# A change to a kernel

A Trainium2 kernel in Tile. Each change is traced through the code before it is run; then its result is given, and at the end why.

## The inputs

From the reference program:

~~~python
D_MODEL = 2048
BATCH = 1
SEQ = 256
DEPTH = 1
HEAD_DIM = 64
N_FOX_HEADS = 16
N_DIL_HEADS = 16
FOX_WIDTH = N_FOX_HEADS * HEAD_DIM
DIL_WIDTH = N_DIL_HEADS * HEAD_DIM
MIX_WIDTH = FOX_WIDTH + DIL_WIDTH
ROPE_THETA = 500000.0
ROPE_DIM = HEAD_DIM // 4
DILATED_PAIRS = ((128, 1), (512, 4), (2048, 16))
Q_BLOCK = 128
PEER_HEADS = 8
PEER_N_KEYS = 128
PEER_N_EXPERTS = PEER_N_KEYS * PEER_N_KEYS
PEER_KEY_DIM = 256
PEER_HALF = PEER_KEY_DIM // 2
PEER_TOPK = 16
PEER_TOKEN_BLOCK = 128
RMS_EPS = 1e-6
IN_COLS = 3 * FOX_WIDTH + N_FOX_HEADS + 3 * DIL_WIDTH
PLE_DIM = 256
D_CONV = D_MODEL // 2
CONV_K = 3
D_REC = D_MODEL // 2
HG_HEAD_DIM = 128
HG_HEADS = D_REC // HG_HEAD_DIM
HG_VDIM = D_REC // HG_HEADS
CHUNK = 64
EPS = 1e-6
LB_FLOOR = 1e-30
IN_SPLITS = [D_CONV, D_CONV, D_CONV, D_CONV,
             D_REC, D_REC, D_REC, D_REC,
             D_MODEL, D_MODEL]
IN_COLS_2 = sum(IN_SPLITS)
_drawn_inputs = setup_inputs
def setup_inputs(seed=0):
    out = dict(first_inputs(seed))
    for name, value in second_inputs(seed + 1).items():
        if name != "x":
            out[name + "_2"] = value
    return out
def setup_inputs(seed=0):
    import zlib
    import numpy as np
    out = dict(_drawn_inputs(seed))
    spreads = {}
    factors = {'fox_out_gain': 4.857,
     'dil_out_gain': 4.738,
     'ffn_norm_gain': 8.0,
     'final_norm_gain': 2.694,
     'norm_mix_g_2': 4.107,
     'hg_norm_g_2': 64.0,
     'ple_norm_g_2': 64.0,
     'final_norm_g_2': 7.724,
     'p_2': 8.0,
     'w_ple_gate_2': 8.0,
     'w_ple_proj_2': 8.0}
    for name, (base, spread) in spreads.items():
        noise = np.random.default_rng([zlib.crc32(name.encode()), seed]).standard_normal(out[name].shape)
        drawn = base * np.exp(spread * noise) if base else spread * noise
        out[name] = __import__('jax').numpy.asarray(drawn.astype(out[name].dtype))
    for name, factor in factors.items():
        out[name] = (out[name] * factor).astype(out[name].dtype)
    return out
~~~

## The kernel

This version passes the check below. Parts that the changes do not touch are left out, as marked.

~~~python
from collections import deque
from contextlib import ExitStack
import concourse.act_sets as act_sets
import concourse.bass as bass
import concourse.tile as tile
from concourse import mybir
from concourse._compat import with_exitstack
F32 = mybir.dt.float32
F32R = mybir.dt.float32r
BF16 = mybir.dt.bfloat16
I32 = mybir.dt.int32
U8 = mybir.dt.uint8
U32 = mybir.dt.uint32
AF = mybir.ActivationFunctionType
OP = mybir.AluOpType
AX = mybir.AxisListType
PSUM = bass.MemoryType.PSUM
DRAM = bass.MemoryType.DRAM
D = 2048
T = 256
EPS = 1e-6
HL = 5
# ... lines 23 to 29 stand in the diff
class Ctx:
    pass
class Stream:
    def __init__(self, k, units):
        self.k, self.units = k, units
        self.raw, self.w, self.done, self.i = {}, {}, 0, 0
    def _half(self, parts=1):
        nc, k = self.k.nc, self.k
        u, i = divmod(self.done, 2)
        if u >= len(self.units):
            return
        self.done += 1
        ap, n = self.units[u]
        if i == 0:
            self.raw = k.p_raw.tile([128, 2080], F32, name="raw", tag="raw")
            for j in range(parts):
                s = slice(j * n // parts, (j + 1) * n // parts)
                nc.sync.dma_start(self.raw[:, s], ap[:, s])
        m = n // 2
        hl = k.p_hl.tile([128, 2, 1040], F32R, name="whl", tag="whl")
        hi, lo, r = hl[:, 0, :m], hl[:, 1, :m], self.raw[:, i * m:(i + 1) * m]
        for s in (slice(0, m // 2), slice(m // 2, m)) if parts > 1 else (slice(0, m),):
            nc.scalar.copy(hi[:, s], r[:, s])
            nc.vector.tensor_sub(lo[:, s], r[:, s], hi[:, s].bitcast(F32))
        self.w.setdefault(u, []).append((hi, lo))
    def next(self):
# ... lines 56 to 58 left out
        return self.w.pop(self.i - 1)
# ... lines 60 to 62 left out
def fm(k, acc, w, act, k0=0, nk=16, part=None):
    ah, al = act
    part = part or (0, nk)
    for j in range(*part):
        hi, lo = w[(j + k0) // 8]
        f = slice((j + k0) % 8 * 128, ((j + k0) % 8 + 1) * 128)
# ... lines 69 to 74 left out
def tm(k, accs, halves, act, kb, first, last, nk=2, n=512, off=0, pitch=None, final=True, toks=(0, 1)):
    ah, al = act
    pitch = pitch or n
    for i, (hi, lo) in enumerate(halves):
        for j in range(nk):
            m = slice(off + j * pitch, off + j * pitch + n)
            kk = kb + i * nk + j
            st, sp = first and i + j == 0, last and i == len(halves) - 1 and j == nk - 1
            for t in toks:
                ts = slice(t * 128, (t + 1) * 128)
# ... lines 85 to 89 left out
def rsqrt(k, out, x, eng=None):
# ... lines 91 to 93 left out
    i = k.p_sm.tile([128, 8], I32, name="rs_i", tag="rs_i")[:, :n]
    a = k.p_sm.tile([128, 8], F32, name="rs_a", tag="rs_a")[:, :n]
    nc.vector.tensor_scalar(i, x.bitcast(I32), 1, None, op0=OP.logical_shift_right)
    nc.vector.tensor_scalar(out.bitcast(I32), i, -1.0, float(0x5F3759DF), op0=OP.mult, op1=OP.add)
    for _ in range(3):
        eng.tensor_mul(a, out, out)
        if eng is nc.vector:
            eng.scalar_tensor_tensor(a, a, -0.5, x, op0=OP.mult, op1=OP.mult)
            eng.scalar_tensor_tensor(out, a, 1.5, out, op0=OP.add, op1=OP.mult)
        else:
            eng.tensor_mul(a, a, x)
            eng.tensor_scalar(a, a, -0.5, 1.5, op0=OP.mult, op1=OP.add)
            eng.tensor_mul(out, out, a)
def bank(k, tag):
    return k.p_ps.tile([128, 512], F32, name=tag, tag=tag)
def exp_ln(k):
    i = [t.name for t in act_sets.SETS].index("natural_log_exp_and_others")
    k.nc.scalar.add_instruction(mybir.InstLoadActFuncSet(
        name=k.nc.get_next_instruction_name(), engine=mybir.EngineType.Activation, ins=[], outs=[],
        act_func_set_id=i))
def after(k, n, f):
    k.due.setdefault(k.tick + n, []).append(f)
def pump(k, n=1):
    for _ in range(n):
        k.tick += 1
        for f in k.due.pop(k.tick, ()):
# ... lines 120 to 125 stand in the diff
def diags(k, r):
    dgs = [k.p_sm.tile([128, 128], F32, name="diag", tag="diag") for t in range(2)]
    for t in range(2):
        k.nc.vector.tensor_scalar_mul(dgs[t], k.ident, r[:, t:t + 1])
    return dgs
def row_bc(k, out, r):
    nc = k.nc
    ps = bank(k, "bg")
    for t, dg in enumerate(r if isinstance(r, list) else diags(k, r)):
        nc.tensor.matmul(ps[:, t * 128:(t + 1) * 128], k.ones, dg, start=True, stop=True)
    nc.vector.tensor_copy(out, ps[:, :256])
def split(k, hi, lo, src, gain=None):
    nc = k.nc
    if gain is None:
        nc.scalar.copy(hi, src)
        nc.vector.tensor_sub(lo, src, hi.bitcast(F32))
    else:
        nc.scalar.mul(hi, src, gain)
        nc.vector.scalar_tensor_tensor(lo, src, gain, hi.bitcast(F32), op0=OP.mult, op1=OP.subtract)
def chunk_T(k, c, gains):
    nc = k.nc
    ah, al = k.act
    for q in range(2):
        ps = bank(k, "bg")
        for e in range(2):
            f = c * 512 + (q * 2 + e) * 128
            for t in range(2):
                nc.tensor.transpose(ps[:, e * 256 + t * 128:e * 256 + (t + 1) * 128],
                                    k.h[:, t, f:f + 128], k.ident)
        for e in range(2):
            kk = c * 4 + q * 2 + e
            split(k, ah[:, kk, :], al[:, kk, :], ps[:, e * 256:(e + 1) * 256], gains[:, kk:kk + 1])
def sumsq_chunk(k, ss, c, toks=(0, 1)):
    nc = k.nc
    for t in toks:
        j = k.p_sm.tile([128, 512], BF16, name="junk", tag="junk", bufs=1)
        s = k.h[:, t, c * 512:(c + 1) * 512]
        nc.scalar.activation(j, s, AF.Square, accum_out=ss[:, t, c:c + 1])
def mean_eps(k, out, ss, n):
    nc = k.nc
    nc.vector.tensor_reduce(out, ss, axis=AX.X, op=OP.add)
    nc.vector.tensor_scalar(out, out, 1.0 / n, EPS, op0=OP.mult, op1=OP.add)
# ... lines 168 to 175 left out
def attention(k, bias, qT, kT, v, mask, on_pair):
    nc = k.nc
    E, ET, OTp = {}, {}, {}
    def s1(h):
        g, e = h // 2, (h % 2) * 64
        ps = bank(k, "bg")
        if bias:
            for i in range(2):
                nc.tensor.matmul(ps[:, :384], bias[1][:, h:h + 1].to_broadcast([16, 128]), bias[0][:, i, :],
                                 start=i == 0, stop=False)
        for t in range(2):
            o = ps[:, :128] if t == 0 else ps[:, 128:384]
            n = 128 * (t + 1)
            nc.tensor.matmul(o, qT[e:e + 64, g, t * 128:(t + 1) * 128], kT[e:e + 64, g, :n],
# ... lines 190 to 192 left out
        for t in range(2):
            s = slice(0, 128) if t == 0 else slice(128, 384)
            nc.vector.tensor_tensor_reduce(lg[:, s], ps[:, s], mask[:, s], 1.0, BIG, op0=OP.add,
                                           op1=OP.min, accum_out=st[:, t:t + 1])
        for t in range(2):
            s = slice(0, 128) if t == 0 else slice(128, 384)
            nc.scalar.activation(lg[:, s], lg[:, s], AF.Exp, bias=st[:, t:t + 1], scale=-1.0,
                                 accum_out=st[:, 2 + t:3 + t])
        nc.vector.reciprocal(st[:, 4:6], st[:, 2:4])
        for t in range(2):
            s = slice(0, 128) if t == 0 else slice(128, 384)
            nc.vector.tensor_scalar_mul(lg[:, s], lg[:, s], st[:, 4 + t:5 + t])
        E[h] = lg
    def s3(h):
        ps = bank(k, "bg")
        e = E.pop(h)
        for b in range(3):
            nc.tensor.transpose(ps[:, b * 128:(b + 1) * 128], e[:, b * 128:(b + 1) * 128], k.ident)
        et = k.p_at.tile([128, 384], F32, name="et", tag="et")
        nc.scalar.copy(et, ps[:, :384])
        ET[h] = et
    def s4(h):
        g, e = h // 2, (h % 2) * 64
        et = ET.pop(h)
        if h % 2 == 0:
            OTp[g] = bank(k, "bg")
# ... lines 219 to 222 left out
        if h % 2:
            on_pair(g, OTp.pop(g))
# ... lines 225 to 232 left out
def phase_attn(k, A):
    nc, st = k.nc, k.stream
    with ExitStack() as ctx:
        p1 = ctx.enter_context(k.tc.tile_pool(name="p1", bufs=1))
        k.p_at = ctx.enter_context(k.tc.tile_pool(name="p_at", bufs=2))
# ... lines 238 to 244 left out
        def x_split(j0, j1):
            for j in range(j0, j1):
                split(k, ah[:, j, :], al[:, j, :], xg[j // 8][:, j % 8, :], k.gn[:, G_ATT + j:G_ATT + j + 1])
# ... lines 248 to 270 left out
        for c in range(2):
            accs = [[bank(k, ("acc", "bg")[c]) for t in range(2)] for s in range(2)]
            for q in range(4):
# ... lines 274 to 280 left out
                if c == 1 and q == 0:
                    nc.scalar.dma_start(fb, A["fb"].to_broadcast([128, 16]))
                    nc.scalar.dma_start(k.cst, A["cst"])
# ... lines 284 to 295 left out
            fv_acc.append(accs)
            if c == 0:
                continue
            for c in range(2):
                for s in range(2):
                    o = c * 520 + s * 260
                    n = min(260, 1024 - o)
                    for t in range(2):
                        acc = fv_acc[c][s][t]
                        nc.scalar.mul(fv[:, t, o:o + n], acc[:, :n], r[:, t:t + 1])
                        if n < 260:
                            nc.vector.scalar_tensor_tensor(zf[:, t, :], acc[:, n:260], r[:, t:t + 1],
                                                           fb, op0=OP.mult, op1=OP.add)
        fz_b = p1.tile([128, 32], F32, name="fz_b")
        def forget():
# ... lines 311 to 313 left out
            nc.vector.scalar_tensor_tensor(a, z, -1.0, z, op0=OP.mult, op1=OP.min)
            nc.scalar.activation(a, a, AF.Exp)
# ... lines 316 to 318 left out
        def forget_sum():
            b = fz_b
            ps = bank(k, "bg")
# ... lines 322 to 324 left out
            nc.scalar.copy(id16, k.ident[:16, :16])
            for o, n in ((0, 128), (128, 256)):
                split(k, cT[:, 0, o:o + n], cT[:, 1, o:o + n], ps[:16, :n])
        k.bg.extend((forget, forget_sum))
# ... lines 329 to 331 left out
        def on_pair(o, sq, goff):
            def f(g, ps):
                split(k, o[0][:, g, :], o[1][:, g, :], ps[:, :256], k.gn[:, goff + g:goff + g + 1])
# ... lines 335 to 341 left out
        for dst, sc in ((fkT, 1.0), (fqT, -0.125)):
            if dst is fqT:
                drain(k)
                k.bg.extend(attention(k, (cT, id16), fqT, fkT, fv, msk[:, M_F:M_F + 384], on_pair(oF, sqF, G_FOX)))
            for g in range(8):
                w = st.next()
                acc = bank(k, "acc")[:, :256]
                fm(k, acc, w, k.act)
                if dst is fkT and g == 0:
                    row_bc(k, Rb, dgs)
                nc.vector.scalar_tensor_tensor(dst[:, g, :], acc, sc, Rb, op0=OP.mult, op1=OP.mult)
                if dst is fkT or g:
                    pump(k)
        cosv = msk[:, M_COS:M_COS + 16].rearrange("p (t f) -> p t f", t=2)
        sinv = msk[:, M_SIN:M_SIN + 16].rearrange("p (t f) -> p t f", t=2)
        for s in range(3):
            for c in range(2):
# ... lines 359 to 364 stand in the diff
                        k.bg.extend(attention(k, None, dqT, dkT, dv, msk[:, M_D:M_D + 384],
                                              on_pair(oD, sqD, G_DIL)))
                    if q < 3:
                        pump(k)
                if s == 2:
                    for t in range(2):
                        nc.scalar.mul(dv[:, t, c * 512:(c + 1) * 512], accs[t], r[:, t:t + 1])
                    pump(k)
                    continue
                rp = k.p_at.tile([128, 2, 512], F32, name="rp", tag="rp", bufs=1)
                for t in range(2):
                    nc.scalar.mul(rp[:, t, :], accs[t], r[:, t:t + 1])
                for t in range(2):
                    hv = rp[:, t, :].rearrange("p (h e) -> p h e", e=64)
                    x1, x2 = hv[:, :, 0:8], hv[:, :, 8:16]
                    cb = cosv[:, t, None, :].to_broadcast([128, 8, 8])
                    sb = sinv[:, t, None, :].to_broadcast([128, 8, 8])
# ... lines 382 to 388 left out
                pump(k)
                def rope_T(rp=rp, c=c, dst=dkT if s == 1 else dqT, sc=1.0 if s == 1 else -0.125):
                    for q in range(2):
                        ps = bank(k, "bg")
                        for e in range(2):
                            for t in range(2):
                                nc.tensor.transpose(ps[:, e * 256 + t * 128:e * 256 + (t + 1) * 128],
                                                    rp[:, t, (q * 2 + e) * 128:(q * 2 + e + 1) * 128], k.ident)
                        nc.scalar.mul(dst[:, c * 4 + q * 2:c * 4 + q * 2 + 2, :].rearrange("p g t -> p (g t)"), ps, sc)
                k.bg.appendleft(rope_T)
        def rms_feat(sq, nm):
            ps = bank(k, "bg")
# ... lines 401 to 404 left out
            nc.vector.tensor_scalar(m, ps[:, :2], 1.0 / 1024, EPS, op0=OP.mult, op1=OP.add)
            o = p1.tile([128, 2], F32, name=nm)
# ... lines 407 to 409 left out
        for half in range(2):
            if half:
                drain(k)
# ... lines 413 to 416 left out
            for c in range(4):
                accs = [bank(k, "acc") for t in range(2)]
                for q in range(2):
                    tm(k, accs, st.next(), o, q * 4, q == 0, q == 1)
                    pump(k, 2)
                for t in range(2):
                    hv = k.h[:, t, c * 512:(c + 1) * 512]
                    nc.vector.scalar_tensor_tensor(hv, accs[t], rr[:, t:t + 1], hv, op0=OP.mult, op1=OP.add)
                if half:
                    sumsq_chunk(k, k.ss, c)
                    k.bg.append(lambda c=c: chunk_T(k, c, k.gn[:, G_FFN:G_FFN + 16]))
def units_peer(A):
    u = [(A["w_pq"][g], 2048) for g in range(16)]
    u += [(A["down"][i], 2048) for i in range(NE)]
    u += [(A["up"][i], 2048) for i in range(NE)]
    return u
# ... lines 433 to 439 stand in the diff
        keys = [pp.tile([128, 8, 128], F32, name="keys", tag="ght%d" % i) for i in range(2)]
        for i in range(2):
# ... lines 442 to 452 stand in the diff
            for t in range(2):
                nc.tensor.matmul(ps[:, t * 128:(t + 1) * 128], qT[:, t * 128:(t + 1) * 128],
                                 keys[g // 8][:, g % 8, :], start=True, stop=True)
            for t in range(2):
                nc.scalar.mul(sct[t][:, g, :], ps[:, t * 128:(t + 1) * 128], r[:, t:t + 1])
        def top16(vals, idx, s, n, between=()):
            between = list(between) + [None] * 5
            w = pw.tile([128, 256], F32, name="tk", tag="tk")[:, :n]
            for f, g in zip((lambda: nc.vector.max(vals[:, 0:8], s),
                             lambda: nc.vector.match_replace(w, vals[:, 0:8], s, -3.0e38),
                             lambda: nc.vector.max_index(idx[:, 0:8], vals[:, 0:8], s),
                             lambda: nc.vector.max(vals[:, 8:16], w),
# ... lines 465 to 468 left out
        def topk(t, h):
            m = {}
            def a(p, between=()):
                if p == 0:
                    m["v"] = pw.tile([128, 2, 16], F32, name="vals", tag="vals")
                    m["i"] = pw.tile([128, 2, 16], U32, name="idx", tag="idx")
                    m["xf"] = pw.tile([128, 2, 16], F32, name="xf", tag="xf")
                top16(m["v"][:, p, :], m["i"][:, p, :], sct[t][:, 2 * h + p, :], 128, between)
                if p == 1:
                    m["cand"] = pw.tile([128, 16, 16], F32, name="cand", tag="cand")
                    nc.gpsimd.tensor_add(m["cand"], m["v"][:, 0, :, None].to_broadcast([128, 16, 16]),
                                         m["v"][:, 1, None, :].to_broadcast([128, 16, 16]))
                    nc.gpsimd.tensor_copy(m["xf"], m["i"])
            def b():
                ci = pw.tile([128, 16], U32, name="ci", tag="ci")
                top16(tv[:, t, h, :], ci, m["cand"].rearrange("p a b -> p (a b)"), 256)
                ab = pw.tile([128, 2, 16], U32, name="ab", tag="ab")
                m["ab"] = pw.tile([128, 2, 16], F32, name="abf", tag="abf")
                nc.vector.tensor_scalar(ab[:, 0, :], ci, 4, None, op0=OP.logical_shift_right)
                nc.vector.tensor_scalar(ab[:, 1, :], ci, 15, None, op0=OP.bitwise_and)
                nc.gpsimd.tensor_copy(m["ab"], ab)
            def c(p):
                o = (i1, i2)[p]
                oh = pw.tile([128, 16, 16], F32, name="oh", tag="oh")
                nc.vector.tensor_tensor(oh, m["ab"][:, p, :, None].to_broadcast([128, 16, 16]),
                                        i16[:, None, :].to_broadcast([128, 16, 16]), op=OP.is_equal)
                nc.gpsimd.tensor_mul(oh, oh, m["xf"][:, p, None, :].to_broadcast([128, 16, 16]))
# ... lines 496 to 504 stand in the diff
                        yield lambda a=a, p=p, c=prev: a(p, (None, (lambda: c(p)) if c else None))
                    yield b
                    prev = c
            yield lambda: prev(0)
# ... lines 509 to 573 stand in the diff
            if g == 0:
                fm(k, acc, w, k.act, part=(0, 12))
                drain(k)
                fm(k, acc, w, k.act, part=(12, 16))
            else:
                fm(k, acc, w, k.act)
            if g == 1:
                ms = k.p_sm.tile([128, 2], F32, name="ms", tag="ms")
                mean_eps(k, ms, k.ss, D)
                rsqrt(k, r, ms)
            if g == 4:
# ... lines 585 to 616 stand in the diff
            w = st.next()
            acc = bank(k, "acc")[:, :256]
            fm(k, acc, w, k.act)
            if i % 4 == 0:
                gh = pw.tile([128, 4, 256], F32, name="ghs", tag="ghs")
            z = pw.tile([128, 256], F32, name="z", tag="z")
            nc.vector.tensor_mul(z, acc, Rb)
# ... lines 624 to 633 stand in the diff
        accs = [[bank(k, "bg" if c < 2 else "acc") for t in range(2)] for c in range(4)]
        ss = k.p_sm.tile([128, 2, 4], F32, name="ss", tag="ss")
        ss2 = k.p_sm.tile([128, 2, 4], F32, name="ss2", tag="ss2")
        k.ss, k.ss2 = ss, ss2
        def add(c):
            for t in range(2):
                hv = k.h[:, t, c * 512:(c + 1) * 512]
# ... lines 641 to 650 stand in the diff
                    for t in range(2):
                        ts = slice(t * 128, (t + 1) * 128)
                        for x, y, last in ((hh, hi, False), (hh, lo, False), (hl, hi, True)):
                            for c in cs:
                                nc.tensor.matmul(accs[2 * s + c][t], x[:, i % 4, ts], y[:, c * 512:(c + 1) * 512],
                                                 start=i == 0 and x is hh and y is hi,
                                                 stop=last and i == NE - 1)
                    if i == NE - 1:
                        add(2 * s + cs[0])
                        if 2 * s + cs[0] == 2:
                            chunk_T(k, 0, k.gfm)
            st.used()
def units_mix(A):
# ... lines 664 to 672 left out
def phase_mix(k, A):
    nc, st = k.nc, k.stream
    with ExitStack() as ctx:
        p3 = ctx.enter_context(k.tc.tile_pool(name="p3", bufs=1))
        pw = ctx.enter_context(k.tc.tile_pool(name="p3w", bufs=2))
# ... lines 678 to 681 left out
        def log1pexp(t, z, bias=None):
# ... lines 683 to 687 left out
            nc.scalar.activation(t, t, AF.Exp, scale=-1.0)
            nc.scalar.activation(t, t, AF.Ln, bias=1.0)
        with ExitStack() as c2:
            ph = c2.enter_context(k.tc.tile_pool(name="ph", bufs=1))
            gf = ph.tile([128, 2048], F32, name="gf", tag="og")
            nc.gpsimd.dma_start(gf, A["g_fin"].to_broadcast([128, 2048]))
            msk = ph.tile([128, 7, 128], U8, name="msk")
            mski = ph.tile([128, 7, 128], I32, name="mski", tag="iv")
# ... lines 696 to 704 left out
            def norms_2():
                m2 = k.p_sm.tile([128, 2], F32, name="ms", tag="ms")
                nc.vector.tensor_reduce(m2, k.ss2, axis=AX.X, op=OP.add)
                nc.gpsimd.tensor_mul(m2, m2, r1)
                nc.gpsimd.tensor_mul(m2, m2, r1)
                nc.gpsimd.tensor_scalar(m2, m2, 1.0 / D, EPS, op0=OP.mult, op1=OP.add)
                rsqrt(k, rr, m2)
                nc.gpsimd.tensor_mul(rr, rr, r1)
            def scale(t):
                nc.gpsimd.tensor_scalar(k.h[:, t, :], k.h[:, t, :], r1[:, t:t + 1], None, op0=OP.mult)
            def gain(c):
                cs = slice(c * 512, (c + 1) * 512)
# ... lines 717 to 719 left out
            def bounds():
# ... lines 721 to 724 left out
                nc.scalar.activation(e0, e0, AF.Exp)
                nc.vector.reciprocal(e1, e0)
# ... lines 727 to 729 left out
                nc.vector.tensor_scalar(lb[:, 1, :], lb[:, 0, :], -1.0, 1.0, op0=OP.mult, op1=OP.add)
                nc.scalar.activation(lb[:, 2, :], lb[:, 1, :], AF.Ln)
                nc.vector.tensor_scalar(lb[:, 3, :], lb[:, 0, :], 1e-30, float(2.0 ** 50), op0=OP.max, op1=OP.mult)
# ... lines 733 to 735 left out
            def og_silu(t, cs):
                sg = pw.tile([128, 512], F32, name="sgo", tag="sgo")
                log1pexp(sg, ogs[0][:, t, cs])
                nc.vector.scalar_tensor_tensor(sg, ogs[0][:, t, cs], 0.0, sg, op0=OP.min, op1=OP.subtract)
                nc.scalar.activation(sg, sg, AF.Exp)
# ... lines 741 to 751 left out
            def io_evac(c, accs):
                cs = slice((c % 2) * 512, (c % 2 + 1) * 512)
                if c == 2:
                    ogs.append(ph.tile([128, 2, 1024], F32, name="og", tag="og"))
# ... lines 756 to 759 left out
            for c in range(4):
                accs = [bank(k, "acc") for t in range(2)]
                if c == 3:
                    dgs = diags(k, rr)
                for q in range(4):
# ... lines 765 to 769 left out
                    pump(k)
# ... lines 771 to 778 left out
            def q_a(p):
                t = pw.tile([128, 2, 256], F32, name="tq", tag="tq", bufs=1)
                log1pexp(t, qs[p])
                after(k, 1, lambda: q_b(p, t))
            def q_b(p, t):
                nc.vector.scalar_tensor_tensor(t, qs[p], 0.0, t, op0=OP.min, op1=OP.subtract)
                nc.scalar.activation(t, t, AF.Exp)
                nc.gpsimd.tensor_mul(qs[p], qs[p], t)
            def f_a(p):
                t = pw.tile([128, 2, 256], F32, name="tf", tag="tf", bufs=1)
# ... lines 789 to 796 left out
            def f_c(p, t):
                u = pw.tile([128, 2, 256], F32, name="tu", tag="tq", bufs=1)
                hs = (2 * p, 2 * p + 1)
                for i, h in enumerate(hs):
                    nc.vector.tensor_scalar(L[p][:, i, :], t[:, i, :], lb[:, 2, h:h + 1], lb[:, 3, h:h + 1],
                                            op0=OP.add, op1=OP.max)
                    nc.scalar.activation(kk[p][:, i, :], kk[p][:, i, :], AF.Exp, bias=lb[:, 2, h:h + 1])
                log1pexp(u, t, [lb[:, 4, h:h + 1] for h in hs])
                after(k, 1, lambda: nc.gpsimd.tensor_add(L[p], L[p], u))
            pend = [None]
            def diag(p):
                ps = bank(k, "bg")
                for i in range(2):
                    for t in range(2):
                        ts = slice(t * 128, (t + 1) * 128)
                        nc.tensor.matmul(ps[:, i * 256 + t * 128:i * 256 + (t + 1) * 128], kk[p][:, i, ts],
                                         qs[p][:, i, ts], start=True, stop=True)
                nc.vector.tensor_mul(aT[:, :, 0:2, :], ps.rearrange("p (i b t) -> p i b t", i=2, b=2),
                                     k.ident[:, None, None, :].to_broadcast([128, 2, 2, 128]))
            def level(p, l):
# ... lines 817 to 820 left out
                nc.scalar.activation(Q[:, :, 1, :], P[:, :, 1, :], AF.Exp)
# ... lines 822 to 824 left out
                else:
                    nc.scalar.activation(K[:, :, 0, :], Sv[:, :, 0, :], AF.Exp)
                nc.vector.tensor_mul(Q[:, :, 1, :], Q[:, :, 1, :], q[:, :, 1, :])
                if l < 7:
                    nb = 256 // m
                    nc.gpsimd.tensor_add(Sv[:, :, 0, :], Sv[:, :, 0, :],
                                         P[:, :, 1, m - 1:m].to_broadcast([128, nb, m]))
                    nc.gpsimd.tensor_add(P[:, :, 1, :], P[:, :, 1, :],
                                         P[:, :, 0, m - 1:m].to_broadcast([128, nb, m]))
                if l:
                    nc.gpsimd.tensor_mul(K[:, :, 0, :], K[:, :, 0, :], kv[:, :, 0, :])
            def prod(l):
                ps = bank(k, "bg")
                Qf, Kf = QK[0][l % 2], QK[1][l % 2]
                if l < 7:
                    for i in range(2):
                        for t in range(2):
                            ts = slice(t * 128, (t + 1) * 128)
                            nc.tensor.matmul(ps[:, i * 256 + t * 128:i * 256 + (t + 1) * 128], Kf[:, i, ts],
                                             Qf[:, i, ts], start=True, stop=True)
                    nc.vector.copy_predicated(aT[:, :, 0:2, :],
                                              msk[:, l, None, None, :].to_broadcast([128, 2, 2, 128]),
                                              ps.rearrange("p (i b t) -> p i b t", i=2, b=2))
                else:
# ... lines 849 to 851 left out
                    nc.scalar.copy(aT[:, :, 2, :], ps[:, :256].rearrange("p (i t) -> p i t", i=2))
# ... lines 853 to 862 left out
            def out(p):
                ps = bank(k, "bg")
                for i in range(2):
                    h = 2 * p + i
                    hs = slice(h * 128, (h + 1) * 128)
                    o = ps[:, i * 256:(i + 1) * 256]
                    nc.tensor.matmul(o[:, :128], aT[:, i, 0, :], iv[:, 0, hs], start=True, stop=True)
                    nc.tensor.matmul(o[:, 128:256], aT[:, i, 2, :], iv[:, 0, hs], start=True, stop=False)
                    nc.tensor.matmul(o[:, 128:256], aT[:, i, 1, :], iv[:, 1, hs], start=False, stop=True)
                s = k.p_sm.tile([128, 8], F32, name="hs", tag="hs")
                for j in range(4):
                    x = k.p_sm.tile([128, 512], BF16, name="junk", tag="junk", bufs=1)
                    nc.scalar.activation(x[:, :128], ps[:, j * 128:(j + 1) * 128], AF.Square,
                                         accum_out=s[:, j:j + 1])
                nc.vector.tensor_scalar(s[:, 0:4], s[:, 0:4], 1.0 / 128, EPS, op0=OP.mult, op1=OP.add)
                rsqrt(k, s[:, 4:8], s[:, 0:4])
                after(k, 1, lambda: out_b(p, ps, s))
            def out_b(p, ps, s):
                y = pw.tile([128, 2, 2, 128], F32, name="yh", tag="yh", bufs=1)
                for i in range(2):
                    for t in range(2):
                        j = i * 2 + t
                        nc.vector.scalar_tensor_tensor(
                            y[:, i, t, :], ps[:, j * 128:(j + 1) * 128], s[:, 4 + j:5 + j],
                            ogs[0][:, t, (2 * p + i) * 128:(2 * p + i + 1) * 128], op0=OP.mult, op1=OP.mult)
                after(k, 1, lambda: yT(p, y))
            def yT(p, y):
                ps = bank(k, "bg")
                for i in range(2):
                    for t in range(2):
                        j = i * 2 + t
                        nc.tensor.transpose(ps[:, j * 128:(j + 1) * 128], y[:, i, t, :], k.ident)
                hi = p3.tile([128, 2, 256], F32R, name="yb0", tag="qs%d" % p)
                lo = p3.tile([128, 2, 256], F32R, name="yb1", tag="kk%d" % p)
                for i in range(2):
                    h = 2 * p + i
                    split(k, hi[:, i, :], lo[:, i, :], ps[:, i * 256:(i + 1) * 256],
                          k.gn[:, G_HG + h:G_HG + h + 1])
                    yb[0][h], yb[1][h] = hi[:, i, :], lo[:, i, :]
            for h in range(8):
                p, i = divmod(h, 2)
# ... lines 904 to 906 left out
                for dst in (qs[p], L[p]):
                    w = st.next()
                    acc = bank(k, "acc")[:, :256]
                    fm(k, acc, w, k.act)
                    nc.vector.tensor_mul(dst[:, i, :], acc, Rb)
                    if i == 1:
                        after(k, 1, lambda p=p, f=q_a if dst is qs[p] else f_a: f(p))
                    if i == 1 and dst is L[p]:
                        k.bg.extend([lambda: None] * (7 if p == 0 else 0))
                        k.bg.extend([lambda p=p, l=l: step(p, l) for l in range(8)])
                    pump(k)
            k.bg.append(lambda: step(4, 0))
            def silu_a(z, y, g):
                t = pw.tile([128, 256], F32, name="sg", tag="sgo")
                log1pexp(t, z)
                after(k, 1, lambda: silu_b(z, y, g, t))
            def silu_b(z, y, g, t):
                nc.vector.scalar_tensor_tensor(t, z, 0.0, t, op0=OP.min, op1=OP.subtract)
                nc.scalar.activation(t, t, AF.Exp)
                nc.gpsimd.tensor_mul(y, y, z)
                def end():
                    nc.vector.tensor_mul(y, y, t)
                    split(k, ya[0][:, g, :], ya[1][:, g, :], y)
                after(k, 1, end)
            for g in range(8):
                z = []
                for s in range(4):
                    w = st.next()
                    acc = bank(k, "acc")[:, :256]
                    fm(k, acc, w, k.act)
                    zt = pw.tile([128, 258], F32, name="cv%d" % s, tag="cv%d" % s, bufs=1 + (s == 3))
                    nc.vector.tensor_mul(zt[:, 2:258], acc, Rb)
                    z.append(zt)
                    if s == 1:
# ... lines 941 to 943 left out
                        y = pw.tile([128, 256], F32, name="cvy", tag="cvy")
                        def conv(u=u, y=y, g=g):
                            cw = [k.gn[:, G_CONV + i * 8 + g:G_CONV + i * 8 + g + 1] for i in range(3)]
                            nc.vector.tensor_scalar_mul(y, u[:, 0:256], cw[0])
                            nc.vector.scalar_tensor_tensor(y, u[:, 1:257], cw[1], y, op0=OP.mult, op1=OP.add)
                            nc.vector.scalar_tensor_tensor(y, u[:, 2:258], cw[2], y, op0=OP.mult, op1=OP.add)
# ... lines 950 to 954 left out
                    pump(k)
            drain(k)
        with ExitStack() as c2:
            ph = c2.enter_context(k.tc.tile_pool(name="ph2", bufs=1))
            mT = [ph.tile([128, 16, 256], F32R, name="mT%d" % i, tag="mT%d" % i) for i in range(2)]
            pT = pw.tile([128, 2, 256], F32, name="pT", tag="tq", bufs=1)
            nc.scalar.dma_start(pT, A["pT"])
            pTs = [ph.tile([128, 2, 256], F32R, name="pTs%d" % i) for i in range(2)]
            split(k, pTs[0], pTs[1], pT)
            for j in range(16):
                gt = pw.tile([128, 2, 256], F32, name="gt", tag="sgo")
                for s in range(2):
                    w = st.next()
                    acc = bank(k, "acc")[:, :256]
                    fm(k, acc, w, k.act)
                    z = gt[:, s, :]
# ... lines 971 to 973 left out
                for s in range(2):
                    acc = bank(k, "acc")[:, :256]
                    fm(k, acc, w, (ya, yb)[s], k0=8 * s, nk=8)
                    nc.vector.tensor_mul(gt[:, s, :], gt[:, s, :], acc)
                nc.gpsimd.tensor_add(gt[:, 0, :], gt[:, 0, :], gt[:, 1, :])
                split(k, mT[0][:, j, :], mT[1][:, j, :], gt[:, 0, :])
            ss = k.p_sm.tile([128, 2, 4], F32, name="ss", tag="ss")
            for c in range(4):
                accs = [bank(k, "acc") for t in range(2)]
                for q in range(4):
                    tm(k, accs, st.next(), mT, q * 4, q == 0, q == 3)
                    pump(k)
# ... lines 986 to 989 left out
                k.bg.append(lambda c=c: chunk_T(k, c, k.gn[:, G_PLE:G_PLE + 16]))
# ... lines 991 to 995 left out
            nc.gpsimd.dma_start(gl, A["g_fin2"].to_broadcast([128, 2048]))
            pr = [p3.tile([128, 2048], F32, name="pr", tag="ya%d" % i) for i in range(2)]
            for u in range(2):
                w = st.next()
                for c in range(2):
                    accs = [bank(k, "acc") for t in range(2)]
                    tm(k, accs, w[c:c + 1], pTs, 0, True, True, final=c == 1)
                    for t in range(2):
                        o = (u * 2 + c) * 512
                        nc.scalar.copy(pr[t][:, o:o + 512], accs[t])
                    pump(k)
            drain(k)
            ss = k.p_sm.tile([128, 2, 4], F32, name="ss", tag="ss")
            r4 = [p3.tile([128, 1], F32, name="r4_%d" % t) for t in range(2)]
            def pg_evac(c, accs, t):
                cs = slice(c * 512, (c + 1) * 512)
                hv = k.h[:, t, cs]
                g = pw.tile([128, 512], F32, name="pg", tag="sgo")
# ... lines 1014 to 1023 left out
            def scale_out(t):
                for c in range(4):
                    cs = slice(c * 512, (c + 1) * 512)
                    hv = k.h[:, t, cs]
                    if c == 3:
                        nc.vector.scalar_tensor_tensor(hv, hv, r4[t], gl[:, cs], op0=OP.mult, op1=OP.mult)
# ... lines 1030 to 1034 left out
            for c in range(4):
                accs = [bank(k, "acc") for t in range(2)]
# ... lines 1037 to 1051 left out
def block_kernel(ctx: ExitStack, tc: tile.TileContext, A, stages=(1, 2, 3)):
# ... lines 1053 to 1055 left out
    k.nc, k.tc, k.bg, k.due, k.tick = nc, tc, deque(), {}, 0
    pc = ctx.enter_context(tc.tile_pool(name="pc", bufs=1))
    k.p_raw = ctx.enter_context(tc.tile_pool(name="p_raw", bufs=3))
    k.p_hl = ctx.enter_context(tc.tile_pool(name="p_hl", bufs=HL))
    k.p_sm = ctx.enter_context(tc.tile_pool(name="p_sm", bufs=2))
    k.p_ps = ctx.enter_context(tc.tile_pool(name="p_ps", bufs=4, space=PSUM))
    k.p_dr = ctx.enter_context(tc.tile_pool(name="p_dr", bufs=1, space=DRAM))
    k.cst = pc.tile([128, C_END], F32, name="cst")
    k.gn = pc.tile([128, G_END], F32, name="gn")
    nc.scalar.dma_start(k.gn, A["gns"])
    if 1 not in stages:
        nc.scalar.dma_start(k.cst, A["cst"])
    exp_ln(k)
    k.gfm = pc.tile([128, 16], F32, name="gfm")
    nc.vector.tensor_mul(k.gfm, k.gn[:, G_FIN:G_FIN + 16], k.gn[:, G_MIX:G_MIX + 16])
    k.ident = k.cst[:, C_ID:C_ID + 128]
# ... lines 1072 to 1077 stand in the diff
        if s in stages:
            units += f(A)
    k.stream = Stream(k, units)
    hio = A["hio"].rearrange("(t p) d -> p t d", p=128) if "hio" in A else None
    if 1 in stages:
        with ExitStack() as c1:
            k.p_ot = c1.enter_context(tc.tile_pool(name="p_ot", bufs=1))
            phase_attn(k, A)
    else:
        nc.scalar.dma_start(k.h, hio)
        k.ss = k.p_sm.tile([128, 2, 4], F32, name="ss", tag="ss")
        k.ss2 = k.p_sm.tile([128, 2, 4], F32, name="ss2", tag="ss2")
# ... lines 1090 to 1098 left out
def layout(x):
# ... lines 1100 to 1132 left out
    a["w_gg"] = fmw(w[:, 8192:12288]).reshape(2, 16, 128, 2048).transpose(1, 0, 2, 3)
    a["w_ab"] = np.concatenate([fmw(f("w_a_out_2")[0]), fmw(f("w_b_out_2")[0])], axis=2)
    a["w_o"] = tmw(f("w_o_2")[0])
    a["w_pg"] = tmw(f("w_ple_gate_2")[0])
    a["w_pp"] = (f("w_ple_proj_2")[0].reshape(2, 128, 2, 2, 512).transpose(2, 1, 3, 0, 4)
                 .reshape(2, 128, 2048))
    a["pT"] = f("p_2")[0, 0].T.reshape(2, 128, 256).transpose(1, 0, 2)
    a["g_fin"] = f("final_norm_gain")[None]
    a["g_fin2"] = f("final_norm_g_2")[None]
    a["gns"] = np.concatenate(
        [col(f("attn_norm_gain")), col(f("fox_out_gain")), col(f("dil_out_gain")), col(f("ffn_norm_gain")),
         col(f("final_norm_gain")), col(f("norm_mix_g_2")), col(f("ple_norm_g_2")),
         f("conv_w_2")[0].reshape(3, 8, 128).transpose(2, 0, 1).reshape(128, 24), col(f("lb_param_2")), col(f("hg_norm_g_2"))], axis=1)
# ... lines 1146 to 1155 stand in the diff
        am[:, M_F + o:M_F + o + n] = np.where(d >= 0, 0.0, BIG)
        cnt = ((d >= 0) & (d <= 128)) * 1.0 + ((d >= 0) & (d % 4 == 0)) + ((d >= 0) & (d % 16 == 0))
        am[:, M_D + o:M_D + o + n] = np.where(cnt > 0, -np.log(np.maximum(cnt, 1.0)), BIG)
    inv = np.float32(500000.0) ** (-np.arange(0, 16, 2, dtype=np.float32) / np.float32(16))
    ang = np.arange(256, dtype=np.float32)[:, None] * inv[None, :].astype(np.float32)
    am[:, M_COS:M_COS + 16] = np.cos(ang).reshape(2, 128, 8).transpose(1, 0, 2).reshape(128, 16)
    am[:, M_SIN:M_SIN + 16] = np.sin(ang).reshape(2, 128, 8).transpose(1, 0, 2).reshape(128, 16)
    a["cst"] = c
    a["amask"] = am
    hm = np.zeros((128, 7, 128), np.int32)
    for l in range(7):
        m = 1 << l
        hm[:, l] = (q // (2 * m) == j // (2 * m)) & (q // m % 2 == 0) & (j // m % 2 == 1)
# ... lines 1169 to 1182 left out
~~~

## The check

Each version is built for the chip and then run in the instruction-level simulator with its race detector on. The run must end, and the outputs must be finite and agree with the reference within bounds. A version can fail by a data race, a semaphore race, a deadlock, NaN or inf, wrong values, a read of memory that it has not written, or a refusal by the build. The simulator fills memory that was never written with NaN and refuses most reads of bytes that still belong to an earlier tile. Tile gives a tile its slot at its first write; tiles of one tag take their slots in the order in which the code first writes them, while other ready work may be reordered; a deadlock over slots is found when the kernel is built.

## Change 1, to the kernel above

~~~diff
--- before.py
+++ after.py
@@ -23,7 +23,7 @@
 BIG = 1e30
 NE = 128
 LN2_50 = 34.657359027997264
-C_ID, C_IOTA, C_TRI, C_ONE, C_I16, C_END = (0, 128, 256, 384, 512, 528)
+C_ID, C_TRI, C_ONE, C_I16, C_PI, C_END = (0, 128, 256, 384, 400, 401)
 M_F, M_D, M_COS, M_SIN, M_END = (0, 384, 768, 784, 800)
 G_ATT, G_FOX, G_DIL, G_FFN, G_FIN, G_MIX, G_PLE, G_CONV, G_LB, G_HG, G_END = (
     0, 16, 24, 32, 48, 64, 80, 96, 120, 128, 136)
@@ -120,6 +120,12 @@
             f()
         if k.bg:
             k.bg.popleft()()
+def zero_gates(k):
+    if k.zeroed < 16:
+        t, c = divmod(k.zeroed, 8)
+        k.nc.scalar.dma_start(k.G[t].rearrange("(c p r n) o -> c p r (n o)", c=8, p=128, r=8)[c],
+                              k.zero[:, None, :].to_broadcast([128, 8, 256]))
+        k.zeroed += 1
 def drain(k):
     while k.bg or k.due:
         pump(k)
@@ -359,6 +365,7 @@
                 accs = [bank(k, "acc") for t in range(2)]
                 for q in range(4):
                     tm(k, accs, st.next(), k.act, q * 4, q == 0, q == 3)
+                    zero_gates(k)
                     if s == 2 and c == 0 and q == 2:
                         drain(k)
                         oD = [p1.tile([128, 8, 256], F32R, name="oD%d" % i, tag=("qkA", "qkB")[i]) for i in range(2)]
@@ -433,7 +440,6 @@
 def phase_peer(k, A):
     nc, st = k.nc, k.stream
     gh_d = k.p_dr.tile([32, 128, 1024], F32, name="gh_d")
-    g_d = k.p_dr.tile([16, 128, 2048], F32, name="g_d")
     with ExitStack() as ctx:
         pp = ctx.enter_context(k.tc.tile_pool(name="pp", bufs=1))
         pw = ctx.enter_context(k.tc.tile_pool(name="pw", bufs=2))
@@ -442,11 +448,10 @@
             nc.scalar.dma_start(keys[i], A["keysT"][:, 8 * i:8 * i + 8, :])
         r = pp.tile([128, 2], F32, name="r_p")
         Rb = pp.tile([128, 256], F32, name="R_p")
-        sct = [pp.tile([128, 16, 128], F32, name="sc", tag="gt%d" % t) for t in range(2)]
+        sct = [pp.tile([128, 16, 128], F32, name="sc") for t in range(2)]
         tv = pp.tile([128, 2, 8, 16], F32, name="tv")
         i1 = pp.tile([128, 2, 8, 16], F32, name="i1")
         i2 = pp.tile([128, 2, 8, 16], F32, name="i2")
-        iota = k.cst[:, C_IOTA:C_IOTA + 128]
         i16 = k.cst[:, C_I16:C_I16 + 16]
         def scores(g, qT):
             ps = bank(k, "bg")
@@ -496,9 +501,9 @@
                 after(k, 2, lambda o=o, oh=oh: nc.vector.tensor_reduce(
                     o[:, t, h, :], oh, axis=AX.X, op=OP.add))
             return a, b, c
-        def topk_steps():
+        def topk_steps(heads):
             prev = None
-            for h in range(8):
+            for h in heads:
                 for t in range(2):
                     a, b, c = topk(t, h)
                     for p in range(2):
@@ -509,65 +514,29 @@
             yield lambda: prev(1)
             yield lambda: None
             yield lambda: None
-        slot = {}
-        def gates():
-            tvf = tv.rearrange("p t h s -> p (t h) s")
-            mx = pw.tile([128, 16], F32, name="mx", tag="mx")
-            nc.vector.tensor_reduce(mx, tvf, axis=AX.X, op=OP.max)
-            nc.vector.tensor_sub(tvf, tvf, mx[:, :, None].to_broadcast([128, 16, 16]))
-            nc.scalar.activation(tvf, tvf, AF.Exp)
-            nc.vector.tensor_reduce(mx, tvf, axis=AX.X, op=OP.add)
-            rc = pw.tile([128, 16], F32, name="rc", tag="mx")
-            nc.vector.reciprocal(rc, mx)
-            nc.vector.tensor_mul(tvf, tvf, rc[:, :, None].to_broadcast([128, 16, 16]))
-        def to_slots():
-            for nm, src in (("i1", i1), ("i2", i2), ("g", tv)):
-                ps = bank(k, "bg")
-                for t in range(2):
-                    nc.tensor.transpose(ps[:, t * 128:(t + 1) * 128],
-                                        src[:, t, :, :].rearrange("p h s -> p (h s)"), k.ident)
-                if nm == "g":
-                    o = pp.tile([128, 2, 256], F32R, name="sl_g")
-                    split(k, o[:, 0, :], o[:, 1, :], ps[:, :256])
-                else:
-                    o = pp.tile([128, 256], F32, name="sl_" + nm)
-                    nc.scalar.copy(o, ps[:, :256])
-                slot[nm] = o
-        gst = {}
-        hot = {}
-        def onehots(q):
-            for j in range(4):
-                t = 4 * q + j
-                a = pw.tile([128, 128], F32R, name="oa", tag="oa", bufs=12)
-                b = pw.tile([128, 2, 128], F32R, name="ob", tag="ob", bufs=12)
-                nc.gpsimd.tensor_scalar(a, iota, slot["i1"][:, t:t + 1], None, op0=OP.is_equal)
-                if j == 3:
-                    for e in range(2):
-                        nc.gpsimd.tensor_scalar(b[:, e, :], iota, slot["i2"][:, t:t + 1],
-                                                slot["g"][:, e, t:t + 1].bitcast(F32),
-                                                op0=OP.is_equal, op1=OP.mult)
-                else:
-                    nc.vector.scalar_tensor_tensor(
-                        b, iota[:, None, :].to_broadcast([128, 2, 128]), slot["i2"][:, t:t + 1],
-                        slot["g"][:, :, t:t + 1].bitcast(F32).to_broadcast([128, 2, 128]),
-                        op0=OP.is_equal, op1=OP.mult)
-                hot[t] = (a, b)
-        def scatter(q):
-            if q % 4 == 0:
-                gst[q // 4] = pw.tile([128, 128, 16], F32, name="gst", tag="gst")
-            ps = [bank(k, "bg") for _ in range(2)]
-            for j in range(4):
-                a, b = hot.pop(4 * q + j)
-                nc.tensor.matmul(ps[j // 2][:, (j % 2) * 256:(j % 2 + 1) * 256], a,
-                                 b.rearrange("p e i -> p (e i)"), start=True, stop=True)
-            for j in range(2):
-                j0 = (q % 4) * 4 + 2 * j
-                v = ps[j].rearrange("p (j e i) -> p e i j", j=2, e=2)
-                o = gst[q // 4][:, :, j0:j0 + 2]
-                nc.scalar.copy(o, v[:, 0])
-                nc.vector.tensor_add(o, o, v[:, 1])
-            if q % 4 == 3:
-                nc.scalar.dma_start(g_d[q // 4], gst.pop(q // 4).rearrange("p i t -> p (i t)"))
+        gate = pp.tile([128, 2, 8, 16], F32, name="gate")
+        dst = pp.tile([128, 2, 8, 16], I32, name="dst")
+        def gates(heads):
+            hs = slice(heads[0], heads[-1] + 1)
+            n = len(heads)
+            for t in range(2):
+                v, g = tv[:, t, hs, :], gate[:, t, hs, :]
+                mx = pw.tile([128, 8], F32, name="mx", tag="mx")[:, :n]
+                nc.vector.tensor_sub(g, v, v[:, :, 0:1].to_broadcast([128, n, 16]))
+                nc.scalar.activation(g, g, AF.Exp)
+                nc.vector.tensor_reduce(mx, g, axis=AX.X, op=OP.add)
+                nc.vector.reciprocal(mx, mx)
+                nc.vector.tensor_mul(g, g, mx[:, :, None].to_broadcast([128, n, 16]))
+                e = pw.tile([128, 8, 16], F32, name="ef", tag="ef")[:, :n]
+                nc.vector.scalar_tensor_tensor(e, i2[:, t, hs, :], 128.0, i1[:, t, hs, :], op0=OP.mult, op1=OP.add)
+                nc.vector.tensor_scalar(dst[:, t, hs, :], e, 128.0, k.cst[:, C_PI:C_PI + 1], op0=OP.mult, op1=OP.add)
+        def scatter(h, s):
+            for t in range(2):
+                nc.gpsimd.indirect_dma_start(
+                    out=k.G[t], out_offset=bass.IndirectOffsetOnAxis(ap=dst[:, t, h, s:s + 1], axis=0),
+                    in_=gate[:, t, h, s:s + 1], in_offset=None, bounds_check=16384 * 128 - 1,
+                    oob_is_err=True, compute_op=OP.add)
+        sc = deque()
         for g in range(16):
             w = st.next()
             acc = bank(k, "acc")[:, :256]
@@ -585,32 +554,29 @@
                 row_bc(k, Rb, r)
             qT = pw.tile([128, 256], F32, name="qT", tag="qT")
             nc.scalar.copy(qT, acc)
-            pump(k)
-            k.bg.append(lambda g=g, qT=qT: scores(g, qT))
-        drain(k)
-        k.bg.extend(topk_steps())
-        k.bg.append(gates)
-        k.bg.append(to_slots)
-        k.bg.append(lambda: onehots(0))
-        k.bg.append(lambda: onehots(1))
-        for q in range(64):
-            k.bg.append(lambda q=q: (scatter(q), onehots(q + 2) if q < 62 else None))
+            pump(k, 1 if g < 2 else 3)
+            k.bg.appendleft(lambda g=g, qT=qT: scores(g, qT))
+            if g in (7, 15):
+                heads = range(4) if g == 7 else range(4, 8)
+                k.bg.extend(topk_steps(heads))
+                k.bg.append(lambda heads=heads: gates(heads))
+                k.bg.append(lambda heads=heads: sc.extend(
+                    lambda h=h, s=s: scatter(h, s) for h in heads for s in range(16)))
         Hs, Gs = {}, {}
         def load_g(j):
-            gt = pp.tile([128, 16, 128], F32, name="gt", tag="gt%d" % (j % 2))
-            nc.gpsimd.dma_start(gt, g_d[:, :, j * 128:(j + 1) * 128].rearrange("g p x -> p g x"))
+            gt = pp.tile([128, 2, 4, 128], F32, name="gt", tag="gt%d" % (j % 2))
+            for t in range(2):
+                nc.scalar.dma_start(gt[:, t], k.G[t].rearrange("(i p t) o -> p i (t o)", p=128, t=128)[:, 4 * j:4 * j + 4])
             Gs[j] = gt
         def make_h(j):
-            ght = pp.tile([128, 4, 256], F32, name="ght", tag="ght%d" % (j % 2))
-            nc.gpsimd.dma_start(ght.rearrange("p a t -> p (a t)"), gh_d[j])
-            gt = Gs[j // 2].rearrange("p g (i t) -> p i g t", t=16)[:, (j % 2) * 4:(j % 2) * 4 + 4]
-            hs = pw.tile([128, 2, 4, 256], F32R, name="hs", tag="gst")
+            ght = pp.tile([128, 4, 2, 128], F32, name="ght", tag="ght%d" % (j % 2))
+            nc.scalar.dma_start(ght.rearrange("p a s t -> p (a s t)"), gh_d[j])
+            hs = pw.tile([128, 2, 4, 256], F32R, name="hs", tag="hs")
             hh, hl = hs[:, 0], hs[:, 1]
-            for a in range(4):
-                g4 = ght[:, a, :].rearrange("p (g t) -> p g t", t=16)
-                nc.vector.tensor_mul(g4, g4, gt[:, a])
-            nc.scalar.copy(hh, ght)
-            nc.vector.tensor_sub(hl, ght, hh.bitcast(F32))
+            nc.vector.tensor_mul(ght, ght, Gs.pop(j).rearrange("p s a t -> p a s t"))
+            g4 = ght.rearrange("p a s t -> p a (s t)")
+            nc.scalar.copy(hh, g4)
+            nc.vector.tensor_sub(hl, g4, hh.bitcast(F32))
             Hs[j] = (hh, hl)
         gh = None
         for i in range(NE):
@@ -624,10 +590,14 @@
             nc.scalar.activation(gh[:, i % 4, :], z, AF.Gelu_apprx_tanh)
             if i % 4 == 3:
                 nc.scalar.dma_start(gh_d[i // 4], gh.rearrange("p a t -> p (a t)"))
-            pump(k)
+            pump(k, 2 if i % 2 else 1)
+            for _ in range(min(2, len(sc))):
+                sc.popleft()()
             if i == NE - 6:
                 drain(k)
+                assert not sc
                 load_g(0)
+                load_g(1)
             if i == NE - 2:
                 make_h(0)
         assert not k.bg
@@ -641,10 +611,10 @@
                 nc.vector.tensor_add(hv, hv, accs[c][t])
         for i in range(NE):
             j = i // 4
-            if i % 8 == 0 and j // 2 + 1 < 16:
-                load_g(j // 2 + 1)
             if i % 4 == 1 and j + 1 < 32:
                 make_h(j + 1)
+                if j + 2 < 32:
+                    load_g(j + 2)
             hh, hl = Hs[j]
             for s, (hi, lo) in enumerate(st.next()):
                 for cs in ((0, 1),) if i < NE - 1 else ((0,), (1,)):
@@ -1072,6 +1042,9 @@
     k.ones = k.cst[:, C_ONE:C_ONE + 128]
     k.tri = k.cst[:, C_TRI:C_TRI + 128]
     k.h = pc.tile([128, 2, 2048], F32, name="h")
+    k.zero, k.zeroed = pc.tile([128, 256], F32, name="zero"), 0
+    nc.gpsimd.memset(k.zero, 0.0)
+    k.G = [k.p_dr.tile([128 * 128 * 128, 1], F32, name="G%d" % t) for t in range(2)]
     k.act = [pc.tile([128, 16, 256], F32R, name="act%d" % i) for i in range(2)]
     units = []
     for s, f in ((1, units_attn), (2, units_peer), (3, units_mix)):
@@ -1146,10 +1119,10 @@
     q, j = np.arange(128)[:, None], np.arange(128)[None, :]
     c = np.zeros((128, C_END), np.float32)
     c[:, C_ID:C_ID + 128] = np.eye(128)
-    c[:, C_IOTA:C_IOTA + 128] = j
     c[:, C_TRI:C_TRI + 128] = q <= j
     c[:, C_ONE:C_ONE + 128] = 1
     c[:, C_I16:C_I16 + 16] = np.arange(16)
+    c[:, C_PI:C_PI + 1] = q
     am = np.zeros((128, M_END), np.float32)
     for t, (o, n) in enumerate(((0, 128), (128, 256))):
         d = (t * 128 + q) - np.arange(n)[None, :]
~~~

### Trace

**Step 1. The hunks in order.**
- Constants: `C_IOTA` goes, `C_PI` is added at column 400, and `C_END` drops to 401.
- `zero_gates`: DMAs on the scalar queue from `k.zero` into `k.G[t]`.
- Attention: one `zero_gates(k)` per `tm` trip of the `s`, `c`, `q` loops.
- `phase_peer`: `g_d` goes. `sct` loses `tag="gt%d" % t` and keeps `name="sc"` for both tiles, in pool `pp` (bufs=1). `iota` goes.
- `topk_steps(heads)` takes a range of heads.
- `gates`, `to_slots`, `onehots` and the matmul `scatter` become `gates(heads)` plus indirect accumulating DMAs into `k.G`. New tiles are `gate`, `dst` and `ef`.
- Score loop: three pumps per trip from g=2, `appendleft` for scores, top-k queued at g=7 and g=15.
- `load_g` / `make_h`: new shapes, tag `gt%d` by j parity, new tag `hs`.
- Expert loops: more pumps, `sc` popped two at a time, `load_g` moved.
- `block_kernel` adds `k.zero` and `k.G`; the host fills `C_PI`.

**Step 2. Constants.** Ident is at 0, tri 128, ones 256, i16 384..399, pi 400. Nothing overlaps. The host writes `c[:, C_PI:C_PI + 1] = q` with q of shape [128,1], so each partition holds its own number. No printed line still uses `C_IOTA`.

**Step 3. Is all of G zeroed?** `k.G[t]` has 2097152 elements; c=8, p=128, r=8 leave n=256. One DMA therefore moves [128, 8, 256], matching the broadcast source. `t, c = divmod(k.zeroed, 8)` gives (0,0) first, (1,0) at the ninth call and (1,7) at the sixteenth. The call site runs 3*2*4 = 24 times, and `if k.zeroed < 16` stops the rest. `k.zero` is written by the memset before any of them. Coverage is complete.

**Step 4. Are the indices right?** `e = i2*128 + i1`, then `dst = e*128 + p`. The maximum is 16383*128+127 = 2097151, below 2^24, so fp32 holds it exactly, and it equals the bounds limit. `load_g` reads `"(i p t) o -> p i (t o)"`, so i is i2, the partition is i1 and t is the token. The removed matmul used `a` (one-hot of i1) as stationary, which also put i1 on partitions. The layouts agree.

**Step 5. Do the accumulates collide?** Within one scatter the index carries `+ p`, so 128 partitions name 128 different elements. Two heads of one token may choose the same expert, and the Trainium skill's DMA page warns that an accumulate beside another access of the same bytes loses a write unless its semaphore is awaited. Each scatter names `out=k.G[t]` in full, and Tile tracks write-after-write on that tile, so consecutive scatters to one G are chained, behind the zeroing as well. The issuing engine is gpsimd, which the accumulate needs.

**Step 6. Gates.** `v[:, :, 0:1]` is the maximum, since `vals[:, 0:8]` comes from `nc.vector.max`; whether the lines left out of `top16` keep that order cannot be read, but the first eight come from the printed `max`. `tv`, `i1` and `i2` for heads 0..3 are queued before `gates(range(4))`. The last reductions use `after(k, 2, ...)`, and the two trailing empty steps give them their ticks. That is in order.

**Step 7. What does the lost tag on `sct` do?** The line is `sct = [pp.tile([128, 16, 128], F32, name="sc") for t in range(2)]`, with `pp` opened at `bufs=1`. Which tag results when none is given? Untagged tiles elsewhere in bufs=1 pools that live together carry distinct names: `"act%d" % i`, `"pTs%d" % i`, `"r4_%d" % t`. `pTs[0]` and `pTs[1]` are both written and both read by `tm`, so one shared slot could not serve them, and the default likely follows the name. Both `sct` tiles have the name "sc", so they share one tag and that tag has one slot of 8192 bytes per partition. Previously the tags `gt0` and `gt1` kept them apart.

**Step 8. Follow it by hand.** scores(0) takes a `bg` bank, runs two matmuls, then `nc.scalar.mul(sct[t][:, g, :], ...)` for t=0 and t=1. The t=0 write gives `sct[0]` the slot. The t=1 write is the first write of `sct[1]` and needs the slot back. `sct[0]` is released only after all its accessors: its scores for g=1..15, and the `top16` reads `sct[t][:, 2 * h + p, :]` through h=7.

Could ready work be reordered past the blocked write? Even if scores(1) ran its t=0 half in another bank, its t=1 half would block too. Each scores bank stays held until its t=1 read. Tag `bg` has four slots, so at most four scores get banks (fewer if `row_bc` takes one). scores(4) finds none, so `sct[0][:, 4, :]` is never written. `sct[0]` is never released and `sct[1]` never gets its slot. The cycle closes on every schedule: the slot waits for later scores, later scores wait for banks, and the banks wait for the slot.

**Step 9. Is there another way out?** The release of `sct[0]` also needs topk of t=0 at h=7, which needs scores(15). No line frees the first tile early, and both are read alternately by `for t in range(2)`. The suspicion stands.

**Step 10. The rest, briefly.** `load_g(0)` and `load_g(1)` fill gt0 and gt1; at i=1 `make_h(1)` runs and then `load_g(2)`, which reuses gt0 after `make_h(0)` at NE-2 has read it. At j=29, `load_g(31)` is the last. `ght` [128,4,2,128] matches `Gs.pop(j).rearrange("p s a t -> p a s t")`. `sc` receives 64 items twice and empties two per trip; about thirty background steps after g=15 leave ample trips before `assert not sc` at i=122. Space shrinks with `oa`, `ob` and `sl_*` gone.

**Step 11. Weighing.** Indices, zeroing, chaining of accumulates and gate loads all close. The one finding is two simultaneously live `sct` tiles under the single name "sc" in a one-slot pool, a slot cycle on every schedule. It would be found while building, ahead of any value. The remaining doubt is only whether an untagged repeated name shares a slot, which Step 7 supports. The forecast is a deadlock.

Verdict before the run: it deadlocks (chance of passing: 7 in 100).

### Result

The version deadlocked.

~~~text
DeadlockException: Deadlock detected!
Tile sc_4010 (needed by I-4175, InstActivation from kernel.py::462) is waiting for a slot of tag 'sc' (without tag= or offset=, a tile's tag is its name) of pool 'pp' (bufs=1); all of that tag's slots are held by sc_4009.
Tile raw_4376 (needed by I-4377, InstDMACopy from kernel.py::47) is waiting for a slot of tag 'raw' (without tag= or offset=, a tile's tag is its name) of pool 'p_raw' (bufs=3); all of that tag's slots are held by raw_4176, raw_4240, raw_4304.
If the tiles on a line above must be live at the same time, raise bufs= for their tag or give some of them another tag.
  line 1152, in kernel: with tile.TileContext(nc) as tc:
~~~

## Trying a fix

Step 7 found it: `sc_4010` is `sct[1]`, first written by the `nc.scalar.mul` at line 462, and `sc_4009` is `sct[0]`, holding the one slot of 'sc' in 'pp'. The `raw_4376` line is likely stalled behind this. Separate tags `gt0` and `gt1` cure it.

~~~diff
--- before.py
+++ after.py
@@ -449,5 +449,5 @@
         r = pp.tile([128, 2], F32, name="r_p")
         Rb = pp.tile([128, 256], F32, name="R_p")
-        sct = [pp.tile([128, 16, 128], F32, name="sc") for t in range(2)]
+        sct = [pp.tile([128, 16, 128], F32, name="sc", tag="gt%d" % t) for t in range(2)]
         tv = pp.tile([128, 2, 8, 16], F32, name="tv")
         i1 = pp.tile([128, 2, 8, 16], F32, name="i1")
~~~

Each `sct` tile gets its own slot. `load_g(0)` and `load_g(1)` take the slots over only after the drain at `NE - 6`, when every `top16` read has been issued. Two slots of 8192 bytes total 16384, as one 'sc' slot and two 4096-byte gate slots did. The new risk is low; what remains is a later fault hidden by the deadlock, perhaps in the accumulating scatters or the space of `k.zero`. Chance of passing: 83 in 100.

The patched version passed the check.

The run confirms that separate tags end the deadlock and that no second fault stops the check; the patched version was not run on a chip. The patch cures the fault. It gives up the change's independent `sct` storage: the first load into each `gt` slot must again wait for the last `top16` read there. The totals of 16384 recount correctly.

## Why change 1 failed

The deciding rule is the one that the message itself states: a tile made without `tag=` or `offset=` takes its name as its tag, and the tiles of a tag share that tag's `bufs` slots. Before the change, the explicit `tag="gt%d" % t` protected both `sct` tiles, which must be live together because `scores` fills both for each `g`.

On a chip. The build stops while the instructions are being ordered, so no program exists and nothing reaches a chip.

The trace in hindsight. The forecast was right. Step 7 decided it, reasoning from names such as `"pTs%d" % i` that the default tag follows the name, so the doubt left in Step 11 is settled.

One count is false. Step 10's "about thirty background steps after g=15" omits the backlog. Trips g=8 to 15 pump 24 steps, 8 of them scores, so 14 of the first 30 remain; with `scores(15)` and the second 30 that makes 45. The trips still suffice, and the patched version passed the check with `assert not sc` in place.

Step 8's cycle through the banks, with its stop at "scores(4)", is not borne out: the message lists no wait for 'bg', and lists one for 'raw', a tag that the step does not mention. In Step 6 the claim that column 0 is the maximum rests partly on left-out lines and on an unprinted property of `max`.

To carry over. When a change leaves tiles without `tag=` or `offset=`, compare their tag's `bufs` with the number of tiles of one name that must be live together: by the message, the name is then the tag and they share its slots.
